# Block of two gated feed-forwards around an RWKV and attention mixer

A Trainium2 kernel in Tile, and a series of changes to it. Each change is traced through the code, then its result is given.

The kernel takes 512 tokens by 1024 channels, runs a gated feed-forward, a mixer that joins a chunked recurrence (32 tokens a chunk) with causal attention, and a second feed-forward followed by a final RMS norm. TensorE forms products in PSUM banks of the pools `pm`, `pr` and `pf`; where more accuracy is wanted, operands are split into float32r high and low parts. VectorE and ScalarE empty the banks and fill tiles of rotating tags such as `t` (four slots) and, for split weights, `whi` and `wlo` (two each). Tile derives the waits for data from the accesses and hands a slot on when every access to the old tile has finished. `tc.issue_after` and the `Queued` wrappers with `on` set add pure issue order within one engine, among other places around the query and key normalisation of `a0`, `b0`, `a1` and `b1`.

## The inputs

The reference program's inputs, by name, type and shape:

~~~text
x: float32 [1, 512, 1024]
ffn1_norm: float32 [1, 1024]
ffn1_w1: float32 [1, 1024, 2816]
ffn1_w3: float32 [1, 1024, 2816]
ffn1_w2: float32 [1, 2816, 1024]
mix_norm: float32 [1, 1024]
w_in: float32 [1, 1024, 5288]
shift_mu: float32 [1, 1696]
rwkv_w0: float32 [1, 512]
rwkv_w_up: float32 [1, 32, 512]
rwkv_a0: float32 [1, 512]
rwkv_a_up: float32 [1, 32, 512]
rwkv_g_up: float32 [1, 96, 512]
rwkv_k_k: float32 [1, 512]
rwkv_k_a: float32 [1, 512]
rwkv_r_k: float32 [1, 8, 64]
rwkv_lnx_g: float32 [1, 512]
rwkv_lnx_b: float32 [1, 512]
rwkv_proj: float32 [1, 512, 1024]
fox_f_bias: float32 [1, 8]
fox_q_norm: float32 [1, 64]
fox_k_norm: float32 [1, 64]
fox_proj: float32 [1, 512, 1024]
w_out: float32 [1, 1024, 1024]
ffn2_norm: float32 [1, 1024]
ffn2_w1: float32 [1, 1024, 2816]
ffn2_w3: float32 [1, 1024, 2816]
ffn2_w2: float32 [1, 2816, 1024]
final_norm: float32 [1024]
~~~

## The kernel

This version passes the check below. Parts that the changes do not touch are left out, as marked.

~~~python
import math
from contextlib import ExitStack
import concourse.bass as bass
import concourse.tile as tile
from concourse import mybir
from concourse.masks import make_identity
from concourse._compat import with_exitstack
F32 = mybir.dt.float32
F32R = mybir.dt.float32r
BF16 = mybir.dt.bfloat16
AF = mybir.ActivationFunctionType
ALU = mybir.AluOpType
AX = mybir.AxisListType
PSUM = bass.MemoryType.PSUM
DRAM = bass.MemoryType.DRAM
P = 128
T = 512
D = 1024
KD = D // P
DFF = 2816
KF = DFF // P
DA = 512
NP = DA // P
C = 32
NC = T // C
NB = T // P
RMS_EPS = 1e-6
LNX_EPS = 64e-5
DEC = math.exp(-0.5)
PAR_FFN1, PAR_MIX, PAR_FFN2, PAR_MU = 0, 8, 16, 24
PAR_MUA, PAR_MUG = 36, 37
PAR_W0, PAR_A0, PAR_KK, PAR_KA, PAR_RK, PAR_LG, PAR_LB = 38, 42, 46, 50, 54, 58, 62
PAR_Q, PAR_K, PAR_F = 66, 67, 68
PAR_N = 69
COL_W = 3 * DA
COL_G = COL_W + 64
COL_Q = COL_W + 160
COL_KF = COL_Q + 512
COL_VF = COL_KF + 512
COL_F = COL_VF + 512
COL_GA = COL_F + 8
COL_GB = COL_GA + D
# ... lines 43 to 49 left out
):
    nc = tc.nc
    class Queued:
        def __init__(q, eng, on=True):
            q.eng, q.last, q.on = eng, None, on
        def __getattr__(q, name):
# ... lines 56 to 62 left out
    dve, act, pe = [Queued(e, False) for e in (nc.vector, nc.scalar, nc.tensor)]
    def written(on):
        for e in (dve, act, pe):
            e.on, e.last = on, None
    cp = ctx.enter_context(tc.tile_pool(name="cp", bufs=1))
    xp = ctx.enter_context(tc.tile_pool(name="xp", bufs=1))
    wp = ctx.enter_context(tc.tile_pool(name="wp", bufs=2))
    tp = ctx.enter_context(tc.tile_pool(name="tp", bufs=4))
    pm = ctx.enter_context(tc.tile_pool(name="pm", bufs=2, space=PSUM))
    pr = ctx.enter_context(tc.tile_pool(name="pr", bufs=3, space=PSUM))
    pf = ctx.enter_context(tc.tile_pool(name="pf", bufs=3, space=PSUM))
    dp = ctx.enter_context(tc.tile_pool(name="dp", bufs=1, space=DRAM))
    def bank(name, pool_=None):
        pool_ = pool_ or pm
        return pool_.tile([P, T], F32, tag="b", name=name)
    def tmp(name, shape=(P, T), dt=F32, tag="t", **kw):
        return tp.tile(list(shape), dt, tag=tag, name=name, **kw)
    ident = cp.tile([P, P], F32, name="ident")
    make_identity(nc, ident)
    identb = cp.tile([P, P], BF16, name="identb")
    dve.tensor_copy(identb[:], ident[:])
    onesr = cp.tile([P, P], F32R, name="onesr")
    ones = onesr[:].bitcast(F32)
    dve.memset(ones, 1.0)
    bonesr = cp.tile([P, P], F32R, name="bonesr")
# ... lines 88 to 91 left out
    center = cp.tile([P, P], F32, name="center")
    dve.scalar_tensor_tensor(center[:], bones, -1.0 / 64, ident[:], op0=ALU.mult, op1=ALU.add)
    epsr = cp.tile([P, 1], F32, name="epsr")
    dve.memset(epsr[:], RMS_EPS)
    epsl = cp.tile([P, 1], F32, name="epsl")
    dve.memset(epsl[:], LNX_EPS)
    onec = cp.tile([P, 1], F32, name="onec")
    gmask = cp.tile([P, 2, C], F32, name="gmask")
    dmask = cp.tile([P, P], BF16, name="dmask")
    sel = cp.tile([P, 8], F32, name="sel")
    loads = []
    def load_raw(aps, kt, n):
        raw = wp.tile([P, kt, n], F32, tag="raw", name="raw", bufs=3)
# ... lines 105 to 108 left out
    def split_w(raw, kt, n, eng=None, hi_eng=None):
        hi = wp.tile([P, kt, n], F32R, tag="whi", name="whi", bufs=2)
        lo = wp.tile([P, kt, n], F32R, tag="wlo", name="wlo", bufs=2)
        (hi_eng or act).copy(hi[:], raw[:])
        (eng or dve).tensor_tensor(lo[:], raw[:], hi[:].bitcast(F32), op=ALU.subtract)
        return hi, lo
    def load_w(aps, kt, n, eng=None):
        return split_w(load_raw(aps, kt, n), kt, n, eng)
    def mm3(ps, whi, wlo, xhi, xlo, first, last, onto=False):
        pe.matmul(ps, whi, xhi, start=first, stop=False, skip_group_check=onto)
        pe.matmul(ps, whi, xlo, start=False, stop=False, skip_group_check=onto)
# ... lines 120 to 124 left out
    def exact(ps, mat, src):
        hi, lo = tmp("shi", dt=F32R), tmp("slo", dt=F32R)
        act.copy(hi[:], src)
        dve.tensor_tensor(lo[:], src, hi[:].bitcast(F32), op=ALU.subtract)
        pe.matmul(ps, mat[:], hi[:], start=True, stop=False)
        pe.matmul(ps, mat[:], lo[:], start=False, stop=True)
# ... lines 131 to 134 left out
    def f32(ap):
        return ap.bitcast(F32)
    edge = ctx.enter_context(tc.tile_pool(name="edge", bufs=1, side="right"))
    edge.tile([P, 48], F32, name="edge")
    xctx = ExitStack()
    rtp = xctx.enter_context(tc.tile_pool(name="xr1", bufs=1, side="right"))
    xQ = [rtp.tile([P, 4, T], F32, name=f"xT{c}") for c in range(KD // 4)]
    xT = [xQ[c // 4][:, c % 4] for c in range(KD)]
    pairs = {}
    def pair(n, c, turn=0):
        if c % 2 == 0:
            tag = f"x{n}{(c // 2 + turn) % 4}"
            pairs[n, c // 2] = xp.tile([P, 2, T], F32R, tag=tag, name=f"x{n}{c}")
        return pairs[n, c // 2][:, c % 2]
    class Norm:
        def __init__(s, gain, turn=0):
            s.hi, s.lo, s.gain, s.n, s.place = [None] * KD, [None] * KD, gain, 0, turn
            s.acc = None
            s.rstd = None
        def scale(s, c, eng=None, src=None):
            g = pc(s.gain + c)
            src = xT[c][:] if src is None else src
            hi, lo = pair("h", c, s.place), pair("l", c, s.place)
            if eng is act:
                high = act.activation(hi[:], src, AF.Copy, scale=g)
            else:
                high = dve.tensor_scalar(hi[:], src, g, None, op0=ALU.mult)
            low = dve.scalar_tensor_tensor(lo[:], src, g, hi[:].bitcast(F32),
                                           op0=ALU.mult, op1=ALU.subtract)
            s.hi[c], s.lo[c] = hi, lo
            return high, low
        def square(s, c, eng=None, src=None):
            src = xT[c][:] if src is None else src
            if s.n == 0:
                s.acc = xp.tile([P, T], F32, tag="acc", name="acc", bufs=2)
                act.activation(s.acc[:], src, AF.Square)
            else:
                sq = tmp("sq")
                act.activation(sq[:], src, AF.Square)
                if s.n < KD - 1:
                    s.tail = (eng or pool).tensor_tensor(s.acc[:], s.acc[:], sq[:], op=ALU.add)
                else:
                    s.last = sq
            s.n += 1
        def add(s, c):
            s.scale(c)
            s.square(c)
# ... lines 182 to 187 left out
        def cols(s, ps, whi, wlo, m, holes=(), ks=range(KD), begin=True, end=True):
            mms = []
            for k in ks:
                with tc.issue_after(holes.pop(0).ins) if holes else ExitStack():
                    mms.append(mm3(ps, whi[:, k, 0:m], wlo[:, k, 0:m], s.hi[k][:], s.lo[k][:],
                                   begin and k == ks[0], end and k == ks[-1]))
            return mms
    par = cp.tile([P, PAR_N], F32, name="par")
    def pc(i):
        return par[:, i:i + 1]
# ... lines 198 to 207 left out
    with tc.tile_pool(name="x0", bufs=1) as x0:
        x0.tile([P, 96], F32, name="lead0")
        qpe, qdve, qact = Queued(pe), Queued(dve), Queued(act)
        xin = [x0.tile([P, NB, P], F32, name=f"xin{c}") for c in range(KD)]
        fraw = [x0.tile([P, KD, P], F32, name=f"fraw{i}") for i in range(2)]
        fhi, flo = [[x0.tile([P, KD, P], F32R, name=f"fw{n}{i}") for i in range(2)] for n in ("hi", "lo")]
        first = [bank(f"f{i}") for i in range(2)]
        def x_in(c):
            nc.sync.dma_start(xin[c][:], x[0, :, c * P:(c + 1) * P].rearrange("(b p) c -> p b c", p=P))
        HEAD = ((0, 2), (2, 4), (4, 8))
# ... lines 218 to 241 left out
        def x_copy(c):
            qact.copy(xT[c][:], xps[c][:])
        def w_hi(i, h):
            k = slice(*HEAD[h])
            qact.copy(fhi[i][:, k], fraw[i][:, k])
        def w_lo(i, h):
            k = slice(*HEAD[h])
            qdve.tensor_tensor(flo[i][:, k], fraw[i][:, k], f32(fhi[i][:, k]), op=ALU.subtract)
# ... lines 250 to 253 left out
        def square(c):
            if c == 0:
                nrm.acc = xp.tile([P, T], F32, tag="acc", name="acc", bufs=2)
                qact.activation(nrm.acc[:], xT[c][:], AF.Square)
            else:
                nrm.last = tmp("sq")
                qact.activation(nrm.last[:], xT[c][:], AF.Square)
        def add():
            qdve.tensor_tensor(nrm.acc[:], nrm.acc[:], nrm.last[:], op=ALU.add)
        def fill(n):
            for _ in range(n):
                qpe.matmul(warm[:, 0:P], ones, ones, start=True, stop=True)
# ... lines 266 to 319 left out
        hi, lo = [wp.tile([P, KD, P], F32R, tag=tag, name=tag, bufs=2) for tag in ("whi", "wlo")]
# ... lines 321 to 343 left out
    def load_params():
        rows = xp.tile([PAR_N, P], F32, tag="rstd", name="rows")
        pool.memset(rows[:], 0.0)
        def par_rows(r, n, ap, w=P):
            nc.sync.dma_start(rows[r:r + n, 0:w], ap.rearrange("(a b) -> a b", b=w))
# ... lines 349 to 366 left out
    PARTS = ((0, 0, 0), (0, 1, 1), (1, 1, 1), (1, 0, 1), (1, 1, 0), (0, 1, 1), (1, 0, 0))
    KH, TH, LO, HI = KF // 2, T // 2, slice(0, D // 2), slice(D // 2, D)
    BLOCKS, EARLY = (KF - 2) // 4, 2
    class Seven:
        def __init__(s, hp, w):
            s.w = w
            s.lo, s.hi = [[hp.tile([P, n, T], F32, name=f"r{m}{g}") for g, n in enumerate((4, 4, 3))] for m in "lh"]
            s.slots, s.junk = [], ()
            s.parts = LO, None
        def hidden(s, j):
            k = j // 2
            return (s.lo, s.hi)[j % 2][k // 4][:, k % 4]
        def second(s, g):
            d = s.lo[g][:, :, TH:]
            dve.tensor_tensor(d, d, s.hi[g][:, :, TH:], op=ALU.subtract)
        def one(s, g):
            s.operand(1, g)
# ... lines 384 to 402 left out
        def load(s, n, g):
            r, c, more = PARTS[n]
            src = s.rows(r, g)[:, :, (LO, HI)[c]]
            if more:
                nc.gpsimd.dma_start(s.sum[g], src, accum_op=ALU.add)
            else:
                with tc.issue_after(loads[-1].ins):
                    nc.sync.dma_start(s.sum[g], src)
# ... lines 411 to 414 left out
        def out(s, ps, b, cols, by):
            o = s.O[b][:, cols]
            s.summed = dve.scalar_tensor_tensor(o, ps, by, o, op0=ALU.mult, op1=ALU.add)
        def power(s, b, cols, to):
            act.activation(s.junk[b % 2][:, 0:cols.stop - cols.start], s.O[b][:, cols], AF.Square,
                           accum_out=to[:, b:b + 1])
        def run(s):
            tc.keep_in_program_order(act.preload_act_table_set("natural_log_exp_and_others"))
            X, Y, Z, V = s.banks
# ... lines 424 to 434 left out
            def put(n, k, *what):
                after.setdefault((n + k // KH, k % KH), []).append(what)
# ... lines 437 to 483 left out
        def done(s, n):
            pass
        def between(s, at):
            pass
        def ending(s, i, k):
            pass
        def finished(s, i, cols):
            pass
    class Wide:
        def __init__(s, hp, kind, nrm, w1, w3, w2, quads, residual, C=None):
            def four(name):
                return [hp.tile([P, 2, T], F32, name=f"{name}{h}")[:] for h in range(2)]
            s.nrm, s.w, s.x, s.residual, s.later = nrm, (w1, w3), quads, residual, ()
            s.seven = sv = kind(hp, w2)
            s.A, s.B, s.C = [four("ca"), four("cd")], four("cb"), C or four("cc")
            s.extra = hp.tile([P, 2, T], F32R, name="extra")
            s.u = [hp.tile([P, 2, T], F32, name=f"u{i}")[:] for i in range(2)]
            q = [hp.tile([P, 2, 4, TH], F32R, name=f"q{i}") for i in range(3)]
            s.q = {n: (t[:, 0], t[:, 1]) for n, t in zip((1, 4, 3), q)}
            s.small = [hp.tile([P, NB], F32, name=f"sm{n}") for n in range(5)]
            s.end = BLOCKS - 1
            s.order = [(b, n) for n in (0, 6) for b in range(EARLY)]
            s.order += [(0, 1), (0, 2), (0, 4), (0, 5), (1, 1), (0, 3), (1, 2), (1, 4), (1, 5)]
            for b in range(EARLY, BLOCKS):
                s.order += [(b, 0), (b - 1, 3), (b - 1, 4)][:3 if b > EARLY else 2] + [(b, n) for n in (1, 2, 6, 5)]
            s.order += [(s.end, 4), (s.end, 3)]
            sv.parts = kind.PARTED
            e, o = [t[:].rearrange("p a t -> p (a t)").rearrange("p (b d) -> p b d", b=2) for t in quads]
            flat = [t.rearrange("p a t -> p (a t)") for t in (*s.C, *s.u)]
            sv.wide, sv.fg = s, flat[2]
            sv.O = [o[:, 0], o[:, 1], flat[0], flat[1]]
            sv.e = [t.rearrange("p (k t) -> p k t", t=TH) for t in (e[:, 0], e[:, 1], flat[3][:, 0:3 * TH])]
            a1, a0 = s.chain(s.end - 1), s.chain(s.end)
            sv.sum = [*a1, *s.B, a0[0], a0[1][:, 0:1]]
        def chain(s, b):
            return s.A[(b + 1) % 2]
        def block(s, b, n, h):
            r, c, more = PARTS[n]
            k0, c0 = (4 * r + 2 * h) * P, (2 + 4 * b) * P
            return s.w[c][k0:k0 + 2 * P, c0:c0 + T].rearrange("(k p) c -> p k c", p=P)
        def plain(s, to, src):
            with tc.issue_after(loads[-1].ins):
                loads.append(nc.sync.dma_start(to, src))
        def add(s, to, b, n, h):
            nc.gpsimd.dma_start(to, s.block(b, n, h), accum_op=ALU.add)
# ... lines 529 to 561 left out
        def places(s):
            def two(tag, n):
                return [wp.tile([P, 2, T], F32R, tag=tag, name="s" + tag, bufs=n)[:] for _ in range(n)]
            raws, his, los = two("raw", 3), two("whi", 2), two("wlo", 2)
            s.ring = [(raws[0], raws[1]), (raws[2], s.extra[:]), (his[0], los[0]), (his[1], los[1])]
        def spots(s):
# ... lines 568 to 573 left out
            def quad(tag):
                return xp.tile([P, 4, TH], F32R, tag=tag, name="w" + tag)[:]
# ... lines 576 to 579 left out
        def normal(s, cs):
            for c in cs:
                x_ = s.x[c // 4][:, c % 4]
                dve.scalar_tensor_tensor(x_, x_, pc(s.nrm.gain + c), s.nrm.rstd[:], op0=ALU.mult, op1=ALU.mult)
        def part(s, n):
            (a11, a12), (a21, a22) = [[x_[:, :, t:t + TH] for x_ in s.x] for t in (0, TH)]
            (s1, s4), (s2, s5) = [[g[1][:, :, t:t + TH] for g in (s.seven.lo, s.seven.hi)] for t in (0, TH)]
            return (a11, s1, s2, a22, s4, s5, a12)[n]
# ... lines 588 to 598 left out
        def cast(s, n):
            act.copy(s.q[n][0], s.part(n))
# ... lines 601 to 619 left out
        def finish(s, m):
# ... lines 621 to 623 left out
            apart = b < EARLY or b == s.end
            def each(f, *a):
                for i in range(2):
                    f(*[t[i][:] for t in a])
            def less(to, of):
                dve.tensor_tensor(to, of, to, op=ALU.subtract)
            def plus(to, of):
                dve.tensor_tensor(to, of, to, op=ALU.add)
            def times(to, by):
                dve.tensor_tensor(to, to, by, op=ALU.mult)
            def scaled(to, func):
                for i in range(2):
                    act.activation(to[i], X[i][:], func, scale=s.rc[:, i:i + 1])
# ... lines 637 to 688 left out
        def root(s):
            nrm = s.nrm
            for i in range(2):
                pe.matmul(s.ssum[:], onesr[:], nrm.sum[i][:], start=i == 0, stop=i == 1)
            nrm.rstd = xp.tile([P, T], F32, tag="rstd", name="rstd")
            act.activation(nrm.rstd[:], s.ssum[:], AF.Ln, bias=epsr[:, 0:1], scale=1.0 / D)
            act.activation(nrm.rstd[:], nrm.rstd[:], AF.Exp, scale=-0.5)
            s.sa = [xp.tile([P, T], F32, tag="acc", name=f"sa{i}", bufs=2)[:] for i in range(2)]
        def column(s, ps):
            s.rc = s.small[4]
            for i in range(2):
                pe.transpose(ps[:, i * P:(i + 1) * P], s.nrm.rstd[:, i * P:(i + 1) * P], ident[:])
            for i in range(2):
                dve.tensor_copy(s.rc[:, i:i + 1], ps[:, i * P:i * P + 1])
# ... lines 703 to 777 left out
    xsave = dp.tile([KD, P, T], F32, name="xsave")
    class Middle(Seven):
        PARTED = LO, None
        def turn(s, c, bs, ps, behind):
            with tc.issue_after(behind.ins):
                for b in bs:
                    s.turned = pe.transpose(ps[:, b * P:(b + 1) * P], s.O[b][:, c * P:(c + 1) * P], ident[:])
        def done(s, n):
            for cols, to, b0 in ((HI, sums[1], 0),) if n == 4 else ((HI, sums[1], 2), (LO, sums[0], 2)) if n == 5 else ():
                for i in range(2):
                    s.power(b0 + i, cols, to)
        def between(s, at):
            X, Y, Z, V = s.banks
# ... lines 791 to 803 left out
        def finished(s, i, cols):
            if i == 0:
                s.power(i, LO, sums[0])
    def tail(s, behind):
        for c in range(4):
            s.turn(c, (1,), s.low[c], behind)
        for c in range(4):
            s.parts = mix.scale(c, act, s.low[c][:])
        with tc.issue_after(s.parts[0].ins):
            s.power(1, LO, sums[0])
    def root(rc):
        dve.tensor_tensor(rc, sums[0][:], sums[1][:], op=ALU.add)
        act.activation(rc, rc, AF.Ln, bias=epsr[:, 0:1], scale=1.0 / D)
        act.activation(rc, rc, AF.Exp, scale=-0.5)
        dg = tmp("dg")
        for b in range(NB):
            dve.tensor_scalar(dg[:, b * P:(b + 1) * P], ident[:], rc[:, b:b + 1], None, op0=ALU.mult)
        return dg
    def spread_root(dg, behind):
# ... lines 823 to 825 left out
        mix.rstd = xp.tile([P, T], F32, tag="rstd", name="rstd")
# ... lines 827 to 833 left out
    op = o1.enter_context(tc.tile_pool(name="o1", bufs=1, side="right"))
    C1 = [op.tile([P, 2, T], F32, name=f"cc{h}")[:] for h in range(2)]
    sums = [op.tile([P, NB], F32, name=f"ss{i}") for i in range(2)]
    with tc.tile_pool(name="hp", bufs=1) as hp:
        hp.tile([P, 96], F32, name="lead")
# ... lines 839 to 862 left out
    W = w_in[0]
    def win(c0, n=P):
        return [(0, W[:, c0:c0 + n])]
    nrm2 = Norm(PAR_FFN2)
    with ExitStack() as mx:
        rp = mx.enter_context(tc.tile_pool(name="rp", bufs=1))
        holes = []
        sctx = ExitStack()
        sp = sctx.enter_context(tc.tile_pool(name="sp", bufs=1))
        G = [[sp.tile([P, NC, 2, C], F32, name=f"G{p}{q}", tag=f"G{p}{q}") for q in range(2)] for p in range(NP)]
        BKs = [sp.tile([P, NC, 2, C], F32, name=f"BK{p}", tag=f"BK{p}") for p in range(NP)]
        def duo(tag, name, dt=F32):
            return sp.tile([P, 2, T], dt, name=name, tag=tag)
# ... lines 876 to 878 left out
        Tall = sp.tile([P, 2 * C * C], F32, name="Tall", tag="Tall")
        small = rp.tile([P, NP + 2], F32, name="small")
# ... lines 881 to 884 left out
        omu = rp.tile([P, PAR_W0 - PAR_MU], F32, name="omu")
        dve.tensor_scalar(omu[:], par[:, PAR_MU:PAR_W0], -1.0, 1.0, op0=ALU.mult, op1=ALU.add)
        def shifted(o, src, rows, mu):
            act.activation(o[0:rows, :], src[0:rows, :], AF.Copy, scale=omu[0:rows, mu - PAR_MU:mu - PAR_MU + 1])
            dve.scalar_tensor_tensor(o[0:rows, 1:T], src[0:rows, 0:T - 1], pc(mu)[0:rows, :], o[0:rows, 1:T],
                                     op0=ALU.mult, op1=ALU.add)
        rc = rp.tile([P, NB], F32, name="rc")
# ... lines 892 to 906 left out
        lr = xctx.enter_context(tc.tile_pool(name="lr", bufs=1, side="right"))
        loraw = lr.tile([P, DA], F32, name="loraw")
        uw, ux = [lr.tile([96, DA], F32R, name=n) for n in ("uw", "ux")]
# ... lines 910 to 918 left out
        la = rp.tile([P, T], F32, name="la", tag="la")
        lg = tmp("lg")
        lgsave = dp.tile([96, T], F32, name="lgsave")
        fz = la
        def normed(ps, rows=P):
            u = tmp("u")
            dve.tensor_tensor(u[0:rows, :], ps[0:rows, :], mix.rstd[0:rows, :], op=ALU.mult)
            return u
        u = normed(psa, 72)
# ... lines 928 to 931 left out
        act.activation(la[0:32, :], la[0:32, :], AF.Tanh)
        act.activation(lg[0:96, :], lg[0:96, :], AF.Sigmoid)
        nc.sync.dma_start(lgsave[:], lg[0:96, :])
        ready = {c0: load_w(win(c0), KD, P) for c0 in (DA, 0)}
        act.on, act.last = True, None
        ready[2 * DA] = load_w(win(2 * DA), KD, P)
        lw, lx = [codes[:, i] for i in range(2)]
        act.copy(lw[q0], la[q0, :])
        act.copy(lw[q2], la[q0, :])
        dve.tensor_tensor(lw[q1], la[q0, :], f32(lw[q0]), op=ALU.subtract)
        act.copy(lx[q1], la[q1, :])
        act.copy(lx[q0], la[q1, :])
        dve.tensor_tensor(lx[q2], la[q1, :], f32(lx[q1]), op=ALU.subtract)
        act.on = False
        zslots = [h for g in G[3] for h in (g[:, 0:8], g[:, 8:16])] + [BKs[3][:, 0:8], BKs[3][:, 8:16]]
        zslots = [h.rearrange("p c a t -> p (c a t)") for h in zslots] + spare[0:2]
        spread = []
        for o, c0, mu in ((spare[2], DA, 4), (spare[3], 0, 0)):
            ps = bank("pk", pf)
            spread = mix.cols(ps[:], *ready.pop(c0), P)
            shifted(o, normed(ps), P, PAR_MU + mu)
        za = []
        for p in range(NP):
            za.append((zslots[2 * p], zslots[2 * p + 1]))
            for i, (w_, x_, par0, o) in enumerate(((uw, lw, PAR_W0, zslots[2 * p]), (ux, lx, PAR_A0, zslots[2 * p + 1]))):
                ps = bank("pz", (pr, pf)[i])
                with tc.issue_after(spread[2 * p + i].ins):
                    pe.matmul(ps[:], w_[0:96, p * P:(p + 1) * P], x_[0:96, :], start=True, stop=True)
                tc.keep_in_program_order(act.activation(o, ps[:], AF.Sigmoid, bias=pc(par0 + p)))
# ... lines 961 to 963 left out
        vtp = fctx.enter_context(tc.tile_pool(name="vtp", bufs=1, side="right"))
        pctx = ExitStack()
        t2 = pctx.enter_context(tc.tile_pool(name="t2", bufs=1, side="right"))
        cmask = t2.tile([P, T], F32, name="cmask")
        pool.memset(cmask[:], 1.0)
        pool.memset(cmask[:].rearrange("p (c t) -> p c t", t=C)[:, :, 0:1], 0.0)
        PC = rp.tile([P, NP, NC], F32, name="PC")
        Ld = dp.tile([P, C, C], F32, name="Ld")
        Td = dp.tile([P, C, C], F32, name="Td")
        V4 = rp.tile([P, NP, T], F32, name="V4", tag="V4")
        vs = [V4[:, p] for p in range(NP)]
        bsave = dp.tile([NP, P, T], F32, name="bsave")
        ch = lambda t: t[:].rearrange("p (c t) -> p c t", t=C)
        alt = {"Pi": Tall[:, 0:T], "kk": Tall[:, T:2 * T], "Pp": Tall[:, 2 * T:2 * T + NC * (C + 1)]}
        def prep(name, p, n=T):
            if p % 2 == 0:
                return alt[name]
            t = t2.tile([P, n], F32, name=name, tag=name)
            return t[:]
        def work(name, dt=F32):
            late = name in ("kka", "rk", "bon")
            return t2.tile([P, T], dt, name=name, tag="sb" if late else "sa", bufs=3 if late else 5)
        def column(c0, p, o, mu):
            ps = bank("pk")
            mms = mix.cols(ps[:], *(ready.pop(c0 + p * P, None) or load_w(win(c0 + p * P), KD, P)), P)
            u = t2.tile([P, T], F32, name="u", tag="u", bufs=3)
            dve.tensor_tensor(u[:], ps[:], mix.rstd[:], op=ALU.mult)
            shifted(o, u, P, PAR_MU + mu + p)
            return mms
        gsave = dp.tile([2 * KD, P, T], F32, name="gsave")
        class Columns:
            def __init__(s, name, at):
                s.ps = bank(name)
                s.w = load_w(win(at), KD, P)
            def go(s, ks=range(KD), behind=()):
                s.mms = mix.cols(s.ps[:], *s.w, P, [behind] if behind else [], ks, ks[0] == 0, ks[-1] == KD - 1)
                return s.mms[-1]
        class Gate(Columns):
            def __init__(s, m):
                s.m = m
                super().__init__("pgt", COL_GA + m * P)
            def out(s, plain=False):
                g = xp.tile([P, T], F32, tag="acc", name="gs", bufs=2)
                if plain:
                    dve.tensor_copy(g[:], s.ps[:])
                elif s.m < NP:
                    dve.tensor_tensor(g[:], s.ps[:], mix.rstd[:], op=ALU.mult)
                else:
                    act.copy(g[:], s.ps[:])
                nc.gpsimd.dma_start(gsave[s.m], g[:])
        def plain_gate(m):
            gate = Gate(m)
            gate.go()
            gate.out()
            return gate.mms
        after = []
        def step(p):
            if p % 3 == 0:
                k, r = spare[2], spare[3]
            else:
                k, r = [t2.tile([P, T], F32, name=f"{n}{p}")[:] for n in "kr"]
            v = vs[p]
            cz, a = za[p]
            BK = BKs[p]
# ... lines 1028 to 1071 left out
            gps = [pr.tile([P, 8, 2, C], F32, tag="b", name="gp") for _ in range(2)]
# ... lines 1073 to 1109 left out
        t2 = fctx.enter_context(tc.tile_pool(name="fx", bufs=1, side="right"))
# ... lines 1111 to 1113 left out
        TT = t2.tile([P, 2 * T], F32, tag="pt", name="TT")
        pool.memset(TT[:], 0.0)
        pool.memset(TT[:, 0:C * C:C + 1], 1.0)
        TT = TT[:].rearrange("p (a b) -> p a b", b=C)
        prod = t2.tile([P, C * C // 4], F32, name="prod", tag="tr", bufs=2)
# ... lines 1119 to 1132 left out
        def heads():
            return [(p, q) for p in range(NP) for q in range(2)]
        def half(q):
            return slice(q * 64, (q + 1) * 64)
        def gate(c0, m, g):
            ps = bank("pgt")
            mix.cols(ps[:], *load_w(win(c0 + m * P), KD, P), P, holes)
            dve.tensor_tensor(g, ps[:], mix.rstd[:], op=ALU.mult)
            with tc.issue_after(qks["last"].ins):
                qks["tanh"] = act.activation(g, g, AF.Tanh, scale=0.5)
        def early(n):
            m = n + NP + 3
            g = xp.tile([P, T], F32, tag="acc", name="gs", bufs=2)
            gate(COL_GA, m, g[:])
            nc.sync.dma_start(gsave[m], g[:])
        class Rows(Columns):
            def __init__(s, p, n):
                s.part = (lambda i: t2.tile([P, T], F32R, name=f"{'hl'[i]}{n}", tag=f"{('qa', 'kb')[n]}{i}")) if p < 2 else None
                c0, s.par0 = ((COL_Q, PAR_Q), (COL_KF, PAR_K))[n]
                s.o = t2.tile([P, T], F32, name=f"qk{c0}{p}", tag=f"qk{c0}{p}")
                s.at = c0 + p * P
            def weights(s):
                super().__init__("pq", s.at)
            def load(s, holes=()):
                s.weights()
                mix.cols(s.ps[:], *s.w, P, holes)
            def out(s):
                dve.tensor_tensor(s.o[:], s.ps[:], mix.rstd[:], op=ALU.mult)
            def high(s):
                s.hi = s.part(0) if s.part else tmp("shi", dt=F32R)
                act.copy(s.hi[:], s.sq[:])
            def square(s):
                s.sq = tmp("qsq")
                act.activation(s.sq[:], s.o[:], AF.Square)
            def sum(s, behind=None):
                lo = s.part(1) if s.part else tmp("slo", dt=F32R)
                dve.tensor_tensor(lo[:], s.sq[:], f32(s.hi[:]), op=ALU.subtract)
                s.ps = bank("pq2", pf)
                with tc.issue_after(behind.ins) if behind else ExitStack():
                    for i, part in enumerate((s.hi, lo)):
                        last = pe.matmul(s.ps[:], bonesr[:], part[:], start=i == 0, stop=i == 1)
                return last
            def log(s):
                s.rn = tmp("qrn")
                act.activation(s.rn[:], s.ps[:], AF.Ln, bias=epsr[:, 0:1], scale=1.0 / 64)
            def root(s):
                qks["last"] = act.activation(s.rn[:], s.rn[:], AF.Exp, scale=-0.5)
            def scale(s):
                dve.scalar_tensor_tensor(s.o[:], s.o[:], pc(s.par0), s.rn[:], op0=ALU.mult, op1=ALU.mult)
        def each(rows, *names):
            for name in names:
                for r in rows:
                    getattr(r, name)()
        def load_qk(p, holes=()):
            rows = [Rows(p, n) for n in range(2)]
            for r in rows:
                r.load(holes)
                r.out()
            for r in rows:
                each([r], "square", "high", "sum")
            for r in rows:
                each([r], "log", "root", "scale")
            qks[p] = [r.o for r in rows]
# ... lines 1196 to 1206 left out
        for b in range(NB):
            o = vtp.tile([P, T], F32, name=f"vt{b}", tag=f"vt{b}")
# ... lines 1209 to 1212 left out
        FR = slice(64, 72)
        nf = t2.tile([P, T], F32, name="nf", tag="tr", bufs=2)
# ... lines 1215 to 1217 left out
        klc = [t2.tile([P, T], F32R, name=f"klc{q}", tag=f"klc{q}") for q in range(2)]
        for q in range(2):
            pool.memset(f32(klc[q][:]), 0.0)
        rows = [Rows(p, n) for p in range(2) for n in range(2)]
        a0, b0, a1, b1 = rows
        for r in (a0, b0):
            r.load()
            act.copy(r.o[:], r.ps[:])
        a1.load()
        b1.weights()
        at = b1.go(range(2))
        written(True)
        dve.last, pe.last = inv, at
        for r in (a0, b0):
            dve.tensor_tensor(r.o[:], r.o[:], mix.rstd[:], op=ALU.mult)
        dve.scalar_tensor_tensor(nf[FR, :], fz[FR, :], 0.0, nf[FR, :], op0=ALU.min, op1=ALU.subtract)
        a0.square()
        a0.high()
        b0.square()
        dve.tensor_tensor_scan(fz[FR, :], ones[FR, 0:1].broadcast_to([8, T]), nf[FR, :], initial=0.0, op0=ALU.mult, op1=ALU.subtract)
        at = b1.go(range(2, 5), a0.sum(at))
        a1.out()
        b0.high()
        ahead = Gate(NP + 2)
        at = b1.go(range(5, 7), b0.sum(at))
        a1.square()
        a0.log()
        a1.high()
        a0.root()
        b1.go(range(7, KD), a1.sum(at))
        for q in range(2):
            o = (1 - q) * 64
            dve.tensor_copy(klc[q][o:o + 8, :], fz[FR, :])
        a0.scale()
        each((b0,), "log", "root", "scale")
        each((a1,), "log", "root")
        b1.out()
        b1.square()
        a1.scale()
        b1.high()
        rooted = act.last
        at = ahead.go(range(7))
        gate_out, ahead = ahead.out, ahead.go(range(7, KD), b1.sum(at))
        for q in range(2):
            o = (1 - q) * 64
            dve.tensor_tensor(klc[q][o + 32:o + 40, :], fz[FR, :], f32(klc[0][FR, :]), op=ALU.subtract)
        each((b1,), "log", "root")
        gate_out(True)
        last = dve.last
        written(False)
        with tc.issue_after(last.ins):
            b1.scale()
        for p in range(2):
            qks[p] = [r.o for r in rows[2 * p:2 * p + 2]]
        RD = [sp.tile([P, 2, NP, 2, 64], F32, name=f"RD{i}", tag=f"RD{i}") for i in range(4)]
# ... lines 1273 to 1280 left out
        def stage(c, behind=None):
            late = ExitStack()
            if behind:
                late.enter_context(tc.issue_after(behind.ins))
            vp = pr.tile([P, NP, 2, 64], F32, tag="b", name="vp")
            for p in range(NP):
                pe.transpose(vp[0:64, p].rearrange("p a b -> p (a b)"), vs[p][:, c * C:(c + 2) * C], ident[:])
            bp = pr.tile([P, NP, 2, 64], F32, tag="b", name="bp")
            for p in range(NP):
                pe.transpose(bp[:, p].rearrange("p a b -> p (a b)"),
                             BKs[p][:, c:c + 2].rearrange("p c a b -> p (c a b)"), ident[:])
            late.close()
            for j in range(2):
                Rj, Dj = Rs[(c + j) % 4], Ds[(c + j) % 4]
                for q in range(2):
                    o = 32 + (1 - q) * 64
                    act.copy(Rj[o:o + 32, :, q, :], vp[j * C:(j + 1) * C, :, q, :])
                    act.copy(Dj[half(1 - q), :, q, :], bp[half(j), :, q, :])
        stage(0)
        read = []
        for c in range(NC):
            R, Rn, Dt = Rs[c % 4], Rs[(c + 1) % 4], Ds[c % 4]
            cs = slice(c * C, (c + 1) * C)
            xps = pr.tile([P, 2, 64], F32, tag="b", name="xps")
# ... lines 1305 to 1309 left out
            Xs = sp.tile([P, 2, 64], F32, tag="Xs", name="Xs", bufs=2)
            read.append(dve.tensor_copy(Xs[:], xps[:]))
            ups = pr.tile([P, 2, 64], F32, tag="b", name="ups")
# ... lines 1313 to 1318 left out
            if c + 1 < NC:
                sps = pr.tile([P, NP, 64], F32, tag="b", name="sps")
                for p, q in heads()[::-1]:
                    hs = pe.matmul(sps[half(q), p, :], Dt[:, p, q, :], R[:, p, q, :], start=True, stop=True)
            yps = pr.tile([P, NP, C], F32, tag="b", name="yps")
# ... lines 1324 to 1332 left out
                stage(c + 2, hy)
            act.copy(V4[:, :, cs], yps[:])
        AHEAD = (1, 6, 9, 12)
        yb, copied = [], []
        pts = t2.tile([P, 2, T], F32, tag="pt", name="pts")
        qb = [rp.tile([P, T], F32R, name="qb0", tag="la"), t2.tile([P, T], F32R, name="qb1", tag="qb1")]
        for p in range(NP):
            qp, kp = qks[p]
            qa = [t2.tile([P, T], F32R, tag=f"qa{q}", name=f"qa{q}") for q in range(2)]
            kb = [t2.tile([P, T], F32R, tag=f"kb{q}", name=f"kb{q}") for q in range(2)]
            for q in range(2):
                h_, g_ = half(q), half(1 - q)
                h = 2 * p + q
                with tc.issue_after(rooted.ins):
                    act.copy(qa[q][h_, :], qp[h_, :])
                    act.copy(qb[q][h_, :], qp[h_, :])
                behind = ExitStack()
                if q:
                    behind.enter_context(tc.issue_after(read[AHEAD[p]].ins))
                    if p:
                        behind.enter_context(tc.issue_after(copied[-2].ins))
                dve.tensor_copy(kb[q][h_, :], kp[h_, :])
                dve.tensor_copy(kb[q][g_, :], kp[h_, :])
                dve.tensor_copy(qb[q][g_, :], sel[g_, h:h + 1].broadcast_to([64, T]))
                if not q:
                    behind.enter_context(tc.issue_after(read[AHEAD[p]].ins))
                dve.tensor_tensor(klc[q][h_, :], kp[h_, :], f32(kb[q][h_, :]), op=ALU.subtract)
                dve.tensor_tensor(qa[q][g_, :], qp[h_, :], f32(qa[q][h_, :]), op=ALU.subtract)
                behind.close()
            mx_ = [tp.tile([P, 2 * NB], F32, tag=f"mx{q}", name=f"mx{q}", bufs=2) for q in range(2)]
            for i, bl in enumerate(((0, 1), (2,), (3,))):
                at = {b: sum(c + 1 for c in bl[:j]) * P for j, b in enumerate(bl)}
                w = sum(b + 1 for b in bl) * P
                lps, trs = [], []
                for q in range(2):
                    lp = pf.tile([P, T], F32, tag="b", name="lp")
                    lps.append(lp)
                    for b in bl:
                        n, bs = (b + 1) * P, slice(b * P, (b + 1) * P)
# ... lines 1372 to 1387 left out
                for q in range(2):
# ... lines 1389 to 1391 left out
                    tr = t2.tile([P, T], F32, tag="tr", name="tr", bufs=2)
                    act.copy(tr[:, 0:w], tpp[:, 0:w])
                    trs.append(tr)
                av = lps[1]
                for j, b in enumerate(bl):
                    for k in range(b + 1):
                        o = at[b] + k * P
                        for q in range(2):
                            h = 2 * p + q
                            pe.matmul(av[half(q), j * P:(j + 1) * P], vt[k][:, h * 64:(h + 1) * 64],
                                      trs[q][:, o:o + P], start=k == 0, stop=k == b)
                copied.append(dve.tensor_copy(qp[:, bl[0] * P:(bl[-1] + 1) * P], av[:, 0:len(bl) * P]))
                if p == 0 and i < 2:
                    load_qk(i + 2, holes)
                elif 3 * p + i < 3 * NP - 1:
                    early(3 * p - 2 + i)
            yb.append(qp)
        def proj(m, wt, y):
            wh, wl = load_w([(0, wt[0][:, m * P:(m + 1) * P])], NP, P)
            ps = bank("ppj")
            for k in range(NP):
                mm3(ps[:], wh[:, k, :], wl[:, k, :], y[k][0], y[k][1], k == 0, k == NP - 1)
            return ps
        def halves(tiles):
            return [t[:, i * 8:(i + 1) * 8].rearrange("p c a t -> p (c a t)") for t in tiles for i in range(2)]
# ... lines 1417 to 1422 left out
        gup = gslot[10]
        nc.sync.dma_start(gup[0:96, :], rwkv_g_up[0])
        lg = gslot[11]
        nc.sync.dma_start(lg[0:96, :], lgsave[:])
        bons = gslot[12:16]
        for p in range(NP):
            nc.sync.dma_start(bons[p], bsave[p])
        for p in range(NP):
            y = vs[p]
            yc = bank("yc", pr)
            pe.matmul(yc[:], center[:], y, start=True, stop=True)
            sq = gslot[8 + p % 2]
            act.activation(sq, yc[:], AF.Square)
            ps = bank("pg", pf)
            pe.matmul(ps[:], bones, sq, start=True, stop=True)
            rn = tslot[p]
            with tc.issue_after(logs.ins):
                act.activation(rn, ps[:], AF.Ln, bias=epsl[:, 0:1], scale=1.0 / 64)
# ... lines 1441 to 1448 left out
        for p in range(NP):
            o = vtp.tile([P, T], F32R, name=f"yh{p}", tag=f"vt{p}")
            l = t2.tile([P, T], F32R, name=f"yl{p}", tag=f"qk{COL_KF}{p}")
            split(o[:], l[:], yb[p][:])
            ybs.append((o[:], l[:]))
        for m in range(KD):
            g = gslot[m]
# ... lines 1456 to 1460 left out
        for m in range(KD):
            nc.gpsimd.dma_start(slot[m], gsave[m])
            if NP <= m < NP + 3:
                with tc.issue_after(read[-1].ins):
                    dve.tensor_tensor(slot[m], slot[m], mix.rstd[:], op=ALU.mult)
        def late_tanh(m, behind):
            if m < NP + 3:
                with tc.issue_after(behind.ins):
# ... lines 1469 to 1471 left out
        rtp = ctx.enter_context(tc.tile_pool(name="xr2", bufs=1, side="right"))
        xS = [rtp.tile([P, 4, T], F32, name=f"xS{c}") for c in range(KD // 4)]
# ... lines 1474 to 1477 left out
        ml = [sp.tile([P, NP, T], F32R, name="ml0", tag="Tall"), rp.tile([P, NP, T], F32R, name="ml1", tag="V4")]
# ... lines 1479 to 1496 left out
    class Last(Seven):
        PARTED = (slice(0, TH), slice(TH, T))
        def part(s, b, cols):
            s.power(b, cols, s.wide.small[0])
            nr = s.wide.small[2]
            dve.tensor_scalar(nr[:, b:b + 1], s.wide.small[0][:, b:b + 1], 1.0 / D, RMS_EPS, op0=ALU.mult, op1=ALU.add)
            o = s.O[b][:, cols]
            dve.tensor_tensor(o, o, s.fg[:, cols], op=ALU.mult)
        def whole(s, b, cols, other):
            rest, nr, r = s.wide.small[1:4]
            s.power(b, cols, rest)
            r, o, o2 = r[:, b:b + 1], s.O[b][:, cols], s.O[b][:, other]
            act.activation(r, rest[:, b:b + 1], AF.Ln, bias=nr[:, b:b + 1], scale=1.0 / D)
            act.activation(r, r, AF.Exp, scale=-0.5)
            act.activation(o2, o2, AF.Copy, scale=r)
            bs = slice(b * P, (b + 1) * P)
            nc.scalar.dma_start(out[0, bs, other], o2)
            def scaled():
                dve.scalar_tensor_tensor(o, o, r, s.fg[:, cols], op0=ALU.mult, op1=ALU.mult)
                nc.sync.dma_start(out[0, bs, cols], o)
            return scaled
        def done(s, n):
            if n == 1:
                nc.sync.dma_start(s.fg, final_norm.unsqueeze(0).broadcast_to([P, D]))
            for i in range(2):
                if n == 4:
                    s.part(i, HI)
                if n == 5:
                    s.part(2 + i, LO)
                    s.whole(2 + i, HI, LO)()
        def finished(s, i, cols):
            if i == 0:
                s.scaled = s.whole(i, LO, HI)
                return
            b, (rest, nr, r) = slice(i, i + 1), s.wide.small[1:4]
            if cols == s.parts[1]:
                rest = s.wide.small[0]
                with tc.issue_after(s.summed.ins):
                    s.scaled()
            s.power(i, cols, rest)
            if cols == s.parts[0]:
                dve.tensor_scalar(nr[:, b], rest[:, b], 1.0 / D, nr[:, b], op0=ALU.mult, op1=ALU.add)
                return
            act.activation(r[:, b], rest[:, b], AF.Ln, bias=nr[:, b], scale=1.0 / D)
            act.activation(r[:, b], r[:, b], AF.Exp, scale=-0.5)
            for j, queue in enumerate((nc.sync, nc.scalar)):
                low, high = [slice(h + j * TH, h + (j + 1) * TH) for h in (0, T)]
                o, o2 = s.O[i][:, low], s.O[i][:, high]
                dve.scalar_tensor_tensor(o, o, r[:, b], s.fg[:, low], op0=ALU.mult, op1=ALU.mult)
                act.activation(o2, o2, AF.Copy, scale=r[:, b])
                nc.sync.dma_start(out[0, P:2 * P, low], o)
                queue.dma_start(out[0, P:2 * P, high], o2)
    osave = dp.tile([NB, P, D], F32, name="osave")
    with tc.tile_pool(name="hp", bufs=1) as hp:
        hp.tile([P, 96], F32, name="lead")
# ... lines 1552 to 1593 left out
_INS = ['x', 'ffn1_norm', 'ffn1_w1', 'ffn1_w3', 'ffn1_w2', 'mix_norm', 'w_in', 'shift_mu',
# ... lines 1595 to 1597 left out
def kernel(**inputs):
# ... lines 1599 to 1603 left out
    for name in _INS:
        a = np.ascontiguousarray(inputs[name])
        arrays[f"in_{name}_dram"] = a
        args.append(nc.dram_tensor(f"in_{name}_dram", a.shape, mybir.dt.from_np(a.dtype), kind="ExternalInput").ap())
    o = nc.dram_tensor("out_0_dram", (1, T, D), F32, kind="ExternalOutput").ap()
# ... lines 1609 to 1613 left out
~~~

## The check

Each version is built for the chip and then run in the instruction-level simulator with its race detector on. The run must end, and the outputs must be finite and agree with the reference within bounds. A version can fail by a data race (a PSUM bank conflict among them), a semaphore race, a deadlock, NaN or inf, wrong values, a read of memory that it has not written, or a refusal by the build. The simulator fills memory that was never written with NaN and refuses most reads of bytes that still belong to an earlier tile. Tile gives a tile its slot at its first write; tiles of one tag take their slots in the order in which the code first writes them, while other ready work may be reordered; a deadlock over slots is found when the kernel is built.

## Change 1, to the kernel above

~~~diff
--- before.py
+++ after.py
@@ -1349,8 +1349,6 @@
                 behind = ExitStack()
                 if q:
                     behind.enter_context(tc.issue_after(read[AHEAD[p]].ins))
-                    if p:
-                        behind.enter_context(tc.issue_after(copied[-2].ins))
                 dve.tensor_copy(kb[q][h_, :], kp[h_, :])
                 dve.tensor_copy(kb[q][g_, :], kp[h_, :])
                 dve.tensor_copy(qb[q][g_, :], sel[g_, h:h + 1].broadcast_to([64, T]))
@@ -1400,7 +1398,7 @@
                             h = 2 * p + q
                             pe.matmul(av[half(q), j * P:(j + 1) * P], vt[k][:, h * 64:(h + 1) * 64],
                                       trs[q][:, o:o + P], start=k == 0, stop=k == b)
-                copied.append(dve.tensor_copy(qp[:, bl[0] * P:(bl[-1] + 1) * P], av[:, 0:len(bl) * P]))
+                dve.tensor_copy(qp[:, bl[0] * P:(bl[-1] + 1) * P], av[:, 0:len(bl) * P])
                 if p == 0 and i < 2:
                     load_qk(i + 2, holes)
                 elif 3 * p + i < 3 * NP - 1:
~~~

The change removes the list `copied` from use and, with it, the `tc.issue_after(copied[-2].ins)` edge on the vector writes of the second head for `p` above 0. Two things are to be checked: whether the writes of `kb[1]`, `qb[1]`, `klc[1]` and `qa[1]`, if issued earlier, wait only on work needing no later vector instruction, and whether each such write still follows every earlier reader of its bytes.

For `p` from 1 to 3 the list held 3 * `p` entries, so `copied[-2]` was the copy of block 2 of the previous pair, which fills `qp[:, 256:384]` of that pair from `av`. The five vector writes under `behind` read `kp` and `qp` of the current pair, `sel`, and the halves of `kb[1]` and `qa[1]` just written from them, so no value reaches them from that copy. `written(False)` has set `dve.on` to False, so a write that is not ready holds nothing back. `kb1` has one slot: the first write of the new `kb[1]` is placed only after every access to the old tile is placed, each with its bank already granted. Any copy those accesses need therefore stands ahead of the write, and no circle forms.

`kb[1]` and `qa[1]` are new tiles, whose first write waits for the release of the old ones, and that release depends on all accessors of the old ones. `klc[1]` and `qb[1]` are one tile for all pairs, written in place, and Tile records the previous pair's reads as write-after-read dependencies. The removed edge was of issue order only; it carried none of these waits, and all of them remain.

Verdict: it passes the check.

Result: the version passed the check.

## Change 2, to the kernel above

~~~diff
--- before.py
+++ after.py
@@ -1434,7 +1434,7 @@
             sq = gslot[8 + p % 2]
             act.activation(sq, yc[:], AF.Square)
             ps = bank("pg", pf)
-            pe.matmul(ps[:], bones, sq, start=True, stop=True)
+            exact(ps[:], bonesr, sq)
             rn = tslot[p]
             with tc.issue_after(logs.ins):
                 act.activation(rn, ps[:], AF.Ln, bias=epsl[:, 0:1], scale=1.0 / 64)
~~~

The change replaces the single float32 matmul of `sq` against `bones` by a call of `exact`, which splits `sq` into two float32r parts and multiplies each by `bonesr`. Two things are to be checked: whether the added `shi` and `slo` tiles get slots of tag `t` without a circular wait, and whether the two accumulated products in `ps` represent the sum of squares within bounds.

`exact` writes `shi` with `act.copy` and `slo` with a vector subtraction, and its own two matmuls are the last readers of both. That makes two `t` tiles for each of the four `p`, in a tag with `bufs=4`, so the pair of `p` = 2 follows the matmuls of `p` = 0. Those matmuls need a `pf` bank; there are three, and the one that they write is read by the `Ln` of its `p`. The `Ln` stands behind `logs`, which is already traced when the edge is made, and `t` tiles of earlier lines take their slots before `shi`. `written(False)` has ended the engine chains. Every wait points to an earlier line, so no circle closes.

`hi` is `sq` rounded to float32r and `lo` is the remainder, so the two add up to `sq` except for the rounding of the remainder. `bonesr` is float32r as well, and `Rows.sum` already uses it for a sum scaled by 1.0 / 64. The first matmul has `start=True`, the second `start=False`; as the Trainium skill's PSUM page states, the second then accumulates onto the first. `ps` holds the sum of squares well within bounds.

Verdict: it passes the check.

Result: the version passed the check.

## Change 3, to the kernel above

~~~diff
--- before.py
+++ after.py
@@ -1523,16 +1523,14 @@
                     s.part(i, HI)
                 if n == 5:
                     s.part(2 + i, LO)
-                    s.whole(2 + i, HI, LO)()
+                    s.whole(2 + i, HI, LO)
         def finished(s, i, cols):
             if i == 0:
-                s.scaled = s.whole(i, LO, HI)
+                s.whole(i, LO, HI)
                 return
             b, (rest, nr, r) = slice(i, i + 1), s.wide.small[1:4]
             if cols == s.parts[1]:
                 rest = s.wide.small[0]
-                with tc.issue_after(s.summed.ins):
-                    s.scaled()
             s.power(i, cols, rest)
             if cols == s.parts[0]:
                 dve.tensor_scalar(nr[:, b], rest[:, b], 1.0 / D, nr[:, b], op0=ALU.mult, op1=ALU.add)
~~~

The change drops every call of the closure `scaled` that `whole` returns, together with the `issue_after(s.summed.ins)` block around one of them, and leaves `whole` itself as it was. Two things are to be checked: whether every row and column range of `out` is still stored by some executed instruction, and whether each stored range has been multiplied by both `r` and `s.fg`.

`LO` is columns 0 to 511 and `HI` columns 512 to 1023. In `whole` the one store that runs is `nc.scalar.dma_start(out[0, bs, other], o2)`. The store of `out[0, bs, cols]` is in the body of `scaled`, which is still defined and returned but never called. `finished` calls `s.whole(i, LO, HI)` for block 0, so rows 0 to 127 receive `HI` only. `done` calls `s.whole(2 + i, HI, LO)` for blocks 2 and 3, so rows 256 to 511 receive `LO` only. Block 1 goes through the loop over `queue`, which stores all 1024 columns in pieces of 256. Three regions of 128 rows by 512 columns have no store: `LO` of block 0 and `HI` of blocks 2 and 3.

What is stored is right. `part` multiplied `o2` by `s.fg` and the `AF.Copy` by `r`, and block 1 receives `r` in its own lines and `s.fg` there for `LO` and from `part` for `HI`.

The three regions of `out` keep memory that was never written, which the simulator fills with NaN, so the output is not finite.

Verdict: it produces NaN or inf.

Result: the version produced NaN or inf.

~~~text
output 0 (1, 512, 1024): relative error nan (under 2e-2 is asked for); farthest at (0, 0, 0): nan for -0.38163214921951294; 196608 of 524288 elements are not finite
~~~

## Change 4, on top of change 1

This one passes the check and is taken as given; some later changes start from it.

~~~diff
--- before.py
+++ after.py
@@ -932,9 +932,7 @@
         act.activation(la[0:32, :], la[0:32, :], AF.Tanh)
         act.activation(lg[0:96, :], lg[0:96, :], AF.Sigmoid)
         nc.sync.dma_start(lgsave[:], lg[0:96, :])
-        ready = {c0: load_w(win(c0), KD, P) for c0 in (DA, 0)}
-        act.on, act.last = True, None
-        ready[2 * DA] = load_w(win(2 * DA), KD, P)
+        head = load_w(win(DA), KD, P)
         lw, lx = [codes[:, i] for i in range(2)]
         act.copy(lw[q0], la[q0, :])
         act.copy(lw[q2], la[q0, :])
@@ -942,13 +940,12 @@
         act.copy(lx[q1], la[q1, :])
         act.copy(lx[q0], la[q1, :])
         dve.tensor_tensor(lx[q2], la[q1, :], f32(lx[q1]), op=ALU.subtract)
-        act.on = False
         zslots = [h for g in G[3] for h in (g[:, 0:8], g[:, 8:16])] + [BKs[3][:, 0:8], BKs[3][:, 8:16]]
         zslots = [h.rearrange("p c a t -> p (c a t)") for h in zslots] + spare[0:2]
         spread = []
         for o, c0, mu in ((spare[2], DA, 4), (spare[3], 0, 0)):
             ps = bank("pk", pf)
-            spread = mix.cols(ps[:], *ready.pop(c0), P)
+            spread = mix.cols(ps[:], *(head if c0 else load_w(win(c0), KD, P)), P)
             shifted(o, normed(ps), P, PAR_MU + mu)
         za = []
         for p in range(NP):
@@ -985,7 +982,7 @@
             return t2.tile([P, T], dt, name=name, tag="sb" if late else "sa", bufs=3 if late else 5)
         def column(c0, p, o, mu):
             ps = bank("pk")
-            mms = mix.cols(ps[:], *(ready.pop(c0 + p * P, None) or load_w(win(c0 + p * P), KD, P)), P)
+            mms = mix.cols(ps[:], *load_w(win(c0 + p * P), KD, P), P)
             u = t2.tile([P, T], F32, name="u", tag="u", bufs=3)
             dve.tensor_tensor(u[:], ps[:], mix.rstd[:], op=ALU.mult)
             shifted(o, u, P, PAR_MU + mu + p)
@@ -1235,37 +1232,37 @@
         a0.high()
         b0.square()
         dve.tensor_tensor_scan(fz[FR, :], ones[FR, 0:1].broadcast_to([8, T]), nf[FR, :], initial=0.0, op0=ALU.mult, op1=ALU.subtract)
-        at = b1.go(range(2, 5), a0.sum(at))
+        at = b1.go(range(2, 6), a0.sum(at))
         a1.out()
         b0.high()
         ahead = Gate(NP + 2)
-        at = b1.go(range(5, 7), b0.sum(at))
+        b1.go(range(6, KD), b0.sum(at))
         a1.square()
         a0.log()
         a1.high()
         a0.root()
-        b1.go(range(7, KD), a1.sum(at))
         for q in range(2):
             o = (1 - q) * 64
             dve.tensor_copy(klc[q][o:o + 8, :], fz[FR, :])
-        a0.scale()
-        each((b0,), "log", "root", "scale")
-        each((a1,), "log", "root")
         b1.out()
         b1.square()
-        a1.scale()
+        b0.log()
+        at = ahead.go(range(2))
+        at = ahead.go(range(2, 6), a1.sum(at))
+        a0.scale()
         b1.high()
-        rooted = act.last
-        at = ahead.go(range(7))
-        gate_out, ahead = ahead.out, ahead.go(range(7, KD), b1.sum(at))
+        b0.root()
+        gate_out, ahead = ahead.out, ahead.go(range(6, KD), b1.sum(at))
+        b0.scale()
         for q in range(2):
             o = (1 - q) * 64
             dve.tensor_tensor(klc[q][o + 32:o + 40, :], fz[FR, :], f32(klc[0][FR, :]), op=ALU.subtract)
+        each((a1,), "log", "root", "scale")
         each((b1,), "log", "root")
-        gate_out(True)
-        last = dve.last
-        written(False)
-        with tc.issue_after(last.ins):
+        rooted = act.last
+        gate_out()
+        act.on = dve.on = False
+        with tc.issue_after(dve.last.ins):
             b1.scale()
         for p in range(2):
             qks[p] = [r.o for r in rows[2 * p:2 * p + 2]]
@@ -1333,7 +1330,7 @@
                 stage(c + 2, hy)
             act.copy(V4[:, :, cs], yps[:])
         AHEAD = (1, 6, 9, 12)
-        yb, copied = [], []
+        yb = []
         pts = t2.tile([P, 2, T], F32, tag="pt", name="pts")
         qb = [rp.tile([P, T], F32R, name="qb0", tag="la"), t2.tile([P, T], F32R, name="qb1", tag="qb1")]
         for p in range(NP):
@@ -1506,13 +1503,11 @@
             r, o, o2 = r[:, b:b + 1], s.O[b][:, cols], s.O[b][:, other]
             act.activation(r, rest[:, b:b + 1], AF.Ln, bias=nr[:, b:b + 1], scale=1.0 / D)
             act.activation(r, r, AF.Exp, scale=-0.5)
+            dve.scalar_tensor_tensor(o, o, r, s.fg[:, cols], op0=ALU.mult, op1=ALU.mult)
             act.activation(o2, o2, AF.Copy, scale=r)
             bs = slice(b * P, (b + 1) * P)
             nc.scalar.dma_start(out[0, bs, other], o2)
-            def scaled():
-                dve.scalar_tensor_tensor(o, o, r, s.fg[:, cols], op0=ALU.mult, op1=ALU.mult)
-                nc.sync.dma_start(out[0, bs, cols], o)
-            return scaled
+            nc.sync.dma_start(out[0, bs, cols], o)
         def done(s, n):
             if n == 1:
                 nc.sync.dma_start(s.fg, final_norm.unsqueeze(0).broadcast_to([P, D]))
@@ -1521,16 +1516,14 @@
                     s.part(i, HI)
                 if n == 5:
                     s.part(2 + i, LO)
-                    s.whole(2 + i, HI, LO)()
+                    s.whole(2 + i, HI, LO)
         def finished(s, i, cols):
             if i == 0:
-                s.scaled = s.whole(i, LO, HI)
+                s.whole(i, LO, HI)
                 return
             b, (rest, nr, r) = slice(i, i + 1), s.wide.small[1:4]
             if cols == s.parts[1]:
                 rest = s.wide.small[0]
-                with tc.issue_after(s.summed.ins):
-                    s.scaled()
             s.power(i, cols, rest)
             if cols == s.parts[0]:
                 dve.tensor_scalar(nr[:, b], rest[:, b], 1.0 / D, nr[:, b], op0=ALU.mult, op1=ALU.add)
~~~

## Change 5, on top of change 4

~~~diff
--- before.py
+++ after.py
@@ -999,11 +999,9 @@
             def __init__(s, m):
                 s.m = m
                 super().__init__("pgt", COL_GA + m * P)
-            def out(s, plain=False):
+            def out(s):
                 g = xp.tile([P, T], F32, tag="acc", name="gs", bufs=2)
-                if plain:
-                    dve.tensor_copy(g[:], s.ps[:])
-                elif s.m < NP:
+                if s.m < NP:
                     dve.tensor_tensor(g[:], s.ps[:], mix.rstd[:], op=ALU.mult)
                 else:
                     act.copy(g[:], s.ps[:])
@@ -1144,7 +1142,6 @@
             nc.sync.dma_start(gsave[m], g[:])
         class Rows(Columns):
             def __init__(s, p, n):
-                s.part = (lambda i: t2.tile([P, T], F32R, name=f"{'hl'[i]}{n}", tag=f"{('qa', 'kb')[n]}{i}")) if p < 2 else None
                 c0, s.par0 = ((COL_Q, PAR_Q), (COL_KF, PAR_K))[n]
                 s.o = t2.tile([P, T], F32, name=f"qk{c0}{p}", tag=f"qk{c0}{p}")
                 s.at = c0 + p * P
@@ -1156,13 +1153,13 @@
             def out(s):
                 dve.tensor_tensor(s.o[:], s.ps[:], mix.rstd[:], op=ALU.mult)
             def high(s):
-                s.hi = s.part(0) if s.part else tmp("shi", dt=F32R)
+                s.hi = tmp("shi", dt=F32R)
                 act.copy(s.hi[:], s.sq[:])
             def square(s):
                 s.sq = tmp("qsq")
                 act.activation(s.sq[:], s.o[:], AF.Square)
             def sum(s, behind=None):
-                lo = s.part(1) if s.part else tmp("slo", dt=F32R)
+                lo = tmp("slo", dt=F32R)
                 dve.tensor_tensor(lo[:], s.sq[:], f32(s.hi[:]), op=ALU.subtract)
                 s.ps = bank("pq2", pf)
                 with tc.issue_after(behind.ins) if behind else ExitStack():
@@ -1223,8 +1220,7 @@
         a1.load()
         b1.weights()
         at = b1.go(range(2))
-        written(True)
-        dve.last, pe.last = inv, at
+        act.on, dve.on, act.last, dve.last = True, True, None, inv
         for r in (a0, b0):
             dve.tensor_tensor(r.o[:], r.o[:], mix.rstd[:], op=ALU.mult)
         dve.scalar_tensor_tensor(nf[FR, :], fz[FR, :], 0.0, nf[FR, :], op0=ALU.min, op1=ALU.subtract)
~~~

The change removes `plain` and `s.part`, takes the `hi` and `lo` tiles of all `Rows` from `tmp`, and orders only the scalar and vector engines. Two things are to be checked: whether every `qsq`, `shi`, `slo` and `qrn` tile gets one of the four `t` slots without waiting on an instruction ordered behind it, and whether the split `go` groups accumulate correctly with `pe.on` False.

Tag `t` has four slots, and every `qsq`, `shi`, `slo` and `qrn` now comes from it. When `b0.log()` is reached in the code, `a0.sum` and `b0.sum` stand before it, so their tiles can be released. Four others are live: `qrn` of `a0`, read last by `a0.scale()`; `qsq` and `shi` of `a1`, both read by `a1.sum`; and `qsq` of `b1`, read by `b1.high()`. The `qrn` of `b0` is a fifth.

None of the four can be freed first. `b1.high()` is a scalar instruction later than `b0.log()`, and `act.on` is True. The subtraction in `a1.sum` must write `slo` of `a1`, a `t` tile that follows the `qrn` of `b0` in the code and so may not take a slot before it. `a0.scale()` is a vector instruction later than that subtraction, and `dve.on` is True. `b0.log()` needs one of the three to go first and each waits for `b0.log()`: the build finds a deadlock.

The `go` groups are not at fault: only `k` = 0 has `start`, and Tile keeps the writes to one bank in code order.

Verdict: it deadlocks.

Result: the version deadlocked.

~~~text
DeadlockException: Deadlock detected!
Tile qb0_4975 (needed by I-4985, InstTensorCopy from kernel.py::1347) is waiting for a slot of tag 'la' of pool 'rp' (bufs=1); all of that tag's slots are held by la_2679.
Tile ga0_6269 (needed by I-6273, InstDMACopy from kernel.py::1453) is waiting for a slot of tag 'RD0' of pool 'sp' (bufs=1); all of that tag's slots are held by RD0_4163.
Tile ga2_6271 (needed by I-6277, InstDMACopy from kernel.py::1453) is waiting for a slot of tag 'RD2' of pool 'sp' (bufs=1); all of that tag's slots are held by RD2_4165.
Tile ga1_6270 (needed by I-6275, InstDMACopy from kernel.py::1453) is waiting for a slot of tag 'RD1' of pool 'sp' (bufs=1); all of that tag's slots are held by RD1_4164.
[cut]
~~~

## Change 6, to the kernel above

~~~diff
--- before.py
+++ after.py
@@ -1511,10 +1511,7 @@
             act.activation(o2, o2, AF.Copy, scale=r)
             bs = slice(b * P, (b + 1) * P)
             nc.scalar.dma_start(out[0, bs, other], o2)
-            def scaled():
-                dve.scalar_tensor_tensor(o, o, r, s.fg[:, cols], op0=ALU.mult, op1=ALU.mult)
-                nc.sync.dma_start(out[0, bs, cols], o)
-            return scaled
+            nc.sync.dma_start(out[0, bs, cols], o)
         def done(s, n):
             if n == 1:
                 nc.sync.dma_start(s.fg, final_norm.unsqueeze(0).broadcast_to([P, D]))
@@ -1523,16 +1520,14 @@
                     s.part(i, HI)
                 if n == 5:
                     s.part(2 + i, LO)
-                    s.whole(2 + i, HI, LO)()
+                    s.whole(2 + i, HI, LO)
         def finished(s, i, cols):
             if i == 0:
-                s.scaled = s.whole(i, LO, HI)
+                s.whole(i, LO, HI)
                 return
             b, (rest, nr, r) = slice(i, i + 1), s.wide.small[1:4]
             if cols == s.parts[1]:
                 rest = s.wide.small[0]
-                with tc.issue_after(s.summed.ins):
-                    s.scaled()
             s.power(i, cols, rest)
             if cols == s.parts[0]:
                 dve.tensor_scalar(nr[:, b], rest[:, b], 1.0 / D, nr[:, b], op0=ALU.mult, op1=ALU.add)
~~~

The change removes the closure `scaled` and its vector multiply, drops its calls, and has `whole` start the store of `o` to `out` directly. Two things are to be checked: whether `o` already carries the factors `r` and `s.fg` when `out[0, bs, cols]` is stored, and whether that store follows the last write of `s.O[b][:, cols]` for every block passed to `whole`.

`part` multiplies by `s.fg` only the columns it is given: `HI` of blocks 0 and 1 when `n` is 4, `LO` of blocks 2 and 3 when `n` is 5. `whole` then receives the opposite half as `cols`: `LO` for block 0 through `finished`, `HI` for blocks 2 and 3 through `done`. On that half, `o`, it runs `s.power(b, cols, rest)`, which only reads it. The `AF.Copy` with `scale=r` acts on `o2`, the other half. The one instruction that gave `o` both `r` and `s.fg` was the `scalar_tensor_tensor` inside `scaled`, now deleted. So `nc.sync.dma_start(out[0, bs, cols], o)` stores `o` without either factor.

The order of that store is sound: it reads `s.O[b][:, cols]`, and Tile makes it wait for the earlier writes of those bytes, such as the addition in `out`. It stores finished but unnormalised sums.

Rows 0 to 127 in columns 0 to 511 and rows 256 to 511 in columns 512 to 1023 are therefore the raw residual, neither divided by its root mean square nor weighted by `final_norm`. These values are finite and wrong.

Verdict: it gives wrong values.

Result: the version gave wrong values.

~~~text
output 0 (1, 512, 1024): relative error 1.614e+00 (under 2e-2 is asked for); farthest at (0, 91, 311): -16.69746971130371 for -4.3572540283203125
~~~

## Change 7, on top of change 4

~~~diff
--- before.py
+++ after.py
@@ -999,11 +999,9 @@
             def __init__(s, m):
                 s.m = m
                 super().__init__("pgt", COL_GA + m * P)
-            def out(s, plain=False):
+            def out(s):
                 g = xp.tile([P, T], F32, tag="acc", name="gs", bufs=2)
-                if plain:
-                    dve.tensor_copy(g[:], s.ps[:])
-                elif s.m < NP:
+                if s.m < NP:
                     dve.tensor_tensor(g[:], s.ps[:], mix.rstd[:], op=ALU.mult)
                 else:
                     act.copy(g[:], s.ps[:])
@@ -1223,8 +1221,7 @@
         a1.load()
         b1.weights()
         at = b1.go(range(2))
-        written(True)
-        dve.last, pe.last = inv, at
+        act.on, dve.on, act.last, dve.last = True, True, None, inv
         for r in (a0, b0):
             dve.tensor_tensor(r.o[:], r.o[:], mix.rstd[:], op=ALU.mult)
         dve.scalar_tensor_tensor(nf[FR, :], fz[FR, :], 0.0, nf[FR, :], op0=ALU.min, op1=ALU.subtract)
~~~

The change removes the `plain` branch of `Gate.out` and replaces `written(True)` by settings that order only the scalar and vector engines, so `pe.on` stays False. Two things are to be checked: whether the matmuls of `b1`, `ahead` and the `sum` calls can be reordered without a circular wait over banks or slots, and whether each accumulation group still begins with its `start` matmul.

`pm` has two banks, held by `pq` of `a1` and of `b1`; the `pgt` of `ahead` needs the one that `a1.out()` empties, and that line stands before `ahead.go(range(2))`. `pf` has three banks for four `pq2`; that of `b1` can follow `a0.log()`, also earlier. In tag `t`, at `b0.log()` the live tiles are `qsq` of `a1`, `qrn` of `a0` and `qsq` of `b1`, so the new `qrn` is the fourth of four. The split tiles use `qa0`, `qa1`, `kb0` and `kb1`, and `a0.sum` and `b0.sum` precede the lines of `a1` and `b1` that reuse them. Every wait points to an earlier line, which agrees with the scalar and vector chains; PE keeps the `behind` edges, which also point to earlier lines. In the later stages PE is unchained, as it is in the kernel above after `written(False)`.

`go` passes `begin` as true only for `ks[0] == 0` and `end` only for the last `k`, so each of the two groups has one `start` and one `stop`. All its matmuls write one `ps`, and Tile keeps writes to one bank in code order; the sums write other banks. `gate_out()` passes no argument, so dropping `plain` alters nothing. The groups begin correctly.

Verdict: it passes the check.

Result: the version passed the check.

## Change 8, on top of change 4

~~~diff
--- before.py
+++ after.py
@@ -999,11 +999,9 @@
             def __init__(s, m):
                 s.m = m
                 super().__init__("pgt", COL_GA + m * P)
-            def out(s, plain=False):
+            def out(s):
                 g = xp.tile([P, T], F32, tag="acc", name="gs", bufs=2)
-                if plain:
-                    dve.tensor_copy(g[:], s.ps[:])
-                elif s.m < NP:
+                if s.m < NP:
                     dve.tensor_tensor(g[:], s.ps[:], mix.rstd[:], op=ALU.mult)
                 else:
                     act.copy(g[:], s.ps[:])
@@ -1156,7 +1154,7 @@
             def out(s):
                 dve.tensor_tensor(s.o[:], s.ps[:], mix.rstd[:], op=ALU.mult)
             def high(s):
-                s.hi = s.part(0) if s.part else tmp("shi", dt=F32R)
+                s.hi = tmp("shi", dt=F32R)
                 act.copy(s.hi[:], s.sq[:])
             def square(s):
                 s.sq = tmp("qsq")
@@ -1223,8 +1221,7 @@
         a1.load()
         b1.weights()
         at = b1.go(range(2))
-        written(True)
-        dve.last, pe.last = inv, at
+        act.on, dve.on, act.last, dve.last = True, True, None, inv
         for r in (a0, b0):
             dve.tensor_tensor(r.o[:], r.o[:], mix.rstd[:], op=ALU.mult)
         dve.scalar_tensor_tensor(nf[FR, :], fz[FR, :], 0.0, nf[FR, :], op0=ALU.min, op1=ALU.subtract)
~~~

The change removes `plain`, leaves `pe.on` False, and takes the `hi` tile of every `Rows` object from `tmp` while `lo` keeps using `s.part`. Two things are to be checked: whether the `qsq`, `shi` and `qrn` tiles get the four `t` slots without waiting on an instruction ordered behind them, and whether `a1.sum` can write its `lo` tile independently of those slots.

Up to `b1.square()` the first writes of tag `t` are `qsq` and `shi` of `a0`, the same of `b0`, `qsq` of `a1`, `qrn` of `a0`, `shi` of `a1` and `qsq` of `b1`. Both `a0.sum` and `b0.sum` stand before that line and release the first four. At `b0.log()` the other four fill the tag: `qsq` and `shi` of `a1`, `qrn` of `a0`, `qsq` of `b1`. The `qrn` of `b0` must wait for one of them. `qsq` of `a1` is read by `a1.high()`, already earlier on the scalar chain, and by the subtraction in `a1.sum`, a vector instruction that no scalar order places after `b0.log()`.

That subtraction writes `lo` from `s.part(1)`, tag `qa1`, not `t`. The previous holder of `qa1` is the `lo` of `a0`, released by the matmuls of `a0.sum`. The vector work before it, such as `b1.out()`, needs only instructions that precede `b0.log()` in the code. So the subtraction runs, `qsq` of `a1` is released and `qrn` of `b0` takes its slot. `a0.scale()` then frees the `qrn` of `a0` for the `shi` of `b1`. The `qrn` of `a1` and of `b1` can follow the matmuls of `a1.sum` and the subtraction of `b1.sum`, both earlier lines.

Verdict: it passes the check.

Result: the version passed the check.
